# A change to a kernel

A Trainium2 kernel in Tile. Each change is traced through the code before it is run; then its result is given, and at the end why.

## The inputs

From the reference program:

~~~python
D_MODEL = 1024
BATCH = 1
SEQ = 512
DEPTH = 2
GRID_W = 64
CTX_LEN = 256
D_CONV = 512
CONV_K = 31
D_SSD = 512
SSD_HEADDIM = 64
SSD_HEADS = D_SSD // SSD_HEADDIM
SSD_GROUPS = 2
SSD_STATE = 128
SSD_CONV_K = 5
SSD_CHUNK = 128
D_BC = SSD_GROUPS * SSD_STATE
D_XBC = D_SSD + 2 * D_BC
D_MIX = D_CONV + D_SSD
D_IN = 2 * D_CONV + D_SSD + D_XBC + 2 * SSD_HEADS
MOE_GROUPS = 4
MOE_PER_GROUP = 4
N_EXPERTS = MOE_GROUPS * MOE_PER_GROUP
MOE_TOPK = 2
EXPERT_FF = 256
RMS_EPS = 1e-6
LN_EPS = 1e-5
kernel_name = "hymba_conformer_ssd_hmoe_prefix_dit"
_drawn_inputs = setup_inputs
def setup_inputs(seed: int = 0) -> dict:
    key = jax.random.key(seed)
    ks = iter(jax.random.split(key, 40))
    f32 = jnp.float32
    def nrm(shape, scale):
        return scale * jax.random.normal(next(ks), shape, f32)
    def gain(shape):
        return 1.0 + nrm(shape, 0.02)
    dt0 = jnp.exp(jax.random.uniform(next(ks), (DEPTH, 2, SSD_HEADS), f32,
                                     math.log(1e-3), math.log(1e-1)))
    return {
        "x": nrm((BATCH, SEQ, D_MODEL), 1.0),
        "c": nrm((BATCH, D_MODEL), 1.0),
        "ctx": nrm((BATCH, CTX_LEN, D_MODEL), 1.0),
        "c_ctx": nrm((D_MODEL,), 1.0),
        "w_ada": nrm((DEPTH, D_MODEL, 6 * D_MODEL), 0.5 * D_MODEL ** -0.5),
        "b_ada": nrm((DEPTH, 6 * D_MODEL), 0.02),
        "g_mix": gain((DEPTH, D_MODEL)),
        "g_ffn": gain((DEPTH, D_MODEL)),
        "w_in": nrm((DEPTH, D_MODEL, D_IN), D_MODEL ** -0.5),
        "conv_w": nrm((DEPTH, CONV_K, D_CONV), CONV_K ** -0.5),
        "conv_b": nrm((DEPTH, D_CONV), 0.02),
        "conv_ln_g": gain((DEPTH, D_CONV)),
        "conv_ln_b": nrm((DEPTH, D_CONV), 0.02),
        "ssd_conv_w": nrm((DEPTH, SSD_CONV_K, D_XBC), SSD_CONV_K ** -0.5),
        "ssd_conv_b": nrm((DEPTH, D_XBC), 0.02),
        "dt_bias": dt0 + jnp.log(-jnp.expm1(-dt0)),
        "a_log": jnp.log(jax.random.uniform(next(ks), (DEPTH, 2, SSD_HEADS), f32, 1.0, 16.0)),
        "d_skip": gain((DEPTH, SSD_HEADS)),
        "ssd_norm_g": gain((DEPTH, D_SSD)),
        "w_out": nrm((DEPTH, D_MIX, D_MODEL), D_MIX ** -0.5),
        "w_router_group": nrm((DEPTH, D_MODEL, MOE_GROUPS), D_MODEL ** -0.5),
        "b_router_group": nrm((DEPTH, MOE_GROUPS), 0.01),
        "w_router_expert": nrm((DEPTH, D_MODEL, N_EXPERTS), D_MODEL ** -0.5),
        "b_router_expert": nrm((DEPTH, N_EXPERTS), 0.01),
        "w_gate": nrm((DEPTH, N_EXPERTS, D_MODEL, EXPERT_FF), D_MODEL ** -0.5),
        "w_up": nrm((DEPTH, N_EXPERTS, D_MODEL, EXPERT_FF), D_MODEL ** -0.5),
        "w_down": nrm((DEPTH, N_EXPERTS, EXPERT_FF, D_MODEL), EXPERT_FF ** -0.5),
        "g_final": gain((D_MODEL,)),
    }
def setup_inputs(seed=0):
    import zlib
    import numpy as np
    out = dict(_drawn_inputs(seed))
    spreads = {}
    factors = {'ctx': 3.786,
     'c_ctx': 3.158,
     'g_mix': 3.989,
     'g_ffn': 3.431,
     'conv_b': 4.487,
     'conv_ln_g': 7.657,
     'conv_ln_b': 6.524,
     'ssd_conv_b': 4.738,
     'd_skip': 64.0,
     'ssd_norm_g': 6.37,
     'b_router_group': 8.0,
     'b_router_expert': 8.0,
     'g_final': 9.855}
    for name, (base, spread) in spreads.items():
        noise = np.random.default_rng([zlib.crc32(name.encode()), seed]).standard_normal(out[name].shape)
        drawn = base * np.exp(spread * noise) if base else spread * noise
        out[name] = jnp.asarray(drawn.astype(out[name].dtype))
    for name, factor in factors.items():
        out[name] = (out[name] * factor).astype(out[name].dtype)
    return out
~~~

## The kernel

This version passes the check below. Parts that the changes do not touch are left out, as marked.

~~~python
from contextlib import ExitStack
import concourse.bass as bass
import concourse.tile as tile
from concourse import mybir
from concourse.bass import ds
from concourse._compat import with_exitstack
F32 = mybir.dt.float32
F32R = mybir.dt.float32r
BF = mybir.dt.bfloat16
I32 = mybir.dt.int32
AF = mybir.ActivationFunctionType
OP = mybir.AluOpType
# ... lines 13 to 15 left out
P = 128
D = 1024
NL, NX = 512, 256
NT = NL + NX
K8 = 8
NE = 16
NH = 8
# ... lines 23 to 26 left out
def bcast(src, offset, ap):
    return bass.AP(tensor=src.tensor, offset=src.offset + offset, ap=ap)
@with_exitstack
def hybrid_kernel(ctx: ExitStack, tc: tile.TileContext, x, c, ctxt, c_ctx, w_ada, b_ada, g_mix, g_ffn,
                  w_in, conv_w, conv_b, conv_ln_g, conv_ln_b, ssd_conv_w, ssd_conv_b, dt_bias, a_log,
                  d_skip, ssd_norm_g, w_out, w_rg, b_rg, w_re, b_re, w_gate, w_up, w_down, g_final,
                  out, dbg=None, stop=None):
    nc = tc.nc
    dbg = dbg or (lambda *a: None)
    V, G, S, T = nc.vector, nc.gpsimd, nc.scalar, nc.tensor
    const = ctx.enter_context(tc.tile_pool(name="const", bufs=1))
    main = ctx.enter_context(tc.tile_pool(name="main", bufs=1))
    sml = ctx.enter_context(tc.tile_pool(name="sml", bufs=2))
    psum = ctx.enter_context(tc.tile_pool(name="psum", bufs=2, space=PSUM))
    dram = ctx.enter_context(tc.tile_pool(name="dram", bufs=1, space=DRAM))
    def mm_tile():
        return psum.tile([P, 1024], F32, name="mm")
    def tp_tile():
# ... lines 45 to 54 stand in the diff
    crow = startp.tile([16, P], F32, name="crow")
    nc.sync.dma_start(out=crow[0:8, :], in_=c[0].rearrange("(k p) -> k p", p=P))
    nc.sync.dma_start(out=crow[8:16, :], in_=c_ctx.rearrange("(k p) -> k p", p=P))
    X = load_x()
    ones = const.tile([P, P], F32, name="ones")
    V.memset(ones, 1.0)
    inv512 = const.tile([P, P], F32, name="inv512")
    V.memset(inv512, 1.0 / 512.0)
    def tri(name, pat, cm, op, dt=F32):
        t = const.tile([P, P], dt, name=name)
        G.affine_select(out=t, in_=ones, pattern=[[pat, P]], compare_op=op, fill=0.0, base=0,
                        channel_multiplier=cm)
        return t
    ident = tri("ident", 1, -1, OP.is_equal)
# ... lines 69 to 77 left out
    G.affine_select(out=sel8, in_=ones[:, 0:8].rearrange("p (j s) -> p j s", s=2),
# ... lines 79 to 82 left out
    G.affine_select(out=tmp4, in_=ones[:, 0:80].rearrange("p (j s) -> p j s", s=20),
                    pattern=[[-32, 4], [-1, 20]], compare_op=OP.is_equal, fill=0.0, base=0,
                    channel_multiplier=1)
    V.tensor_reduce(selsum, tmp4.rearrange("p j s -> p s j"), axis=AX.X, op=OP.add)
    iota128 = const.tile([P, P], F32, name="iota128")
    G.iota(iota128, pattern=[[1, P]], base=0, channel_multiplier=0, allow_small_or_imprecise_dtypes=True)
    tokid = const.tile([P, 6], F32, name="tokid")
    G.iota(tokid, pattern=[[P, 6]], base=0, channel_multiplier=1, allow_small_or_imprecise_dtypes=True)
    base16 = const.tile([P, 16], F32, name="base16")
    G.iota(base16, pattern=[[P, 16]], base=0, channel_multiplier=0, allow_small_or_imprecise_dtypes=True)
# ... lines 93 to 96 left out
    def columns(rows, n, name, pool=const):
        ps = sm_tile()
        T.transpose(ps[:, :n], rows, ident[:n, :n])
# ... lines 100 to 104 left out
    S.activation(csil, ccol, AF.Silu)
    cstat = const.tile([P, K8, 16, 2], F32, name="cstat")
    V.tensor_copy(cstat, csil.rearrange("p (s k) -> p k s", s=2)[:, :, None, :].to_broadcast([P, K8, 16, 2]))
# ... lines 108 to 110 left out
    dsk = const.tile([P, 2, 8], F32, name="dsk")
    rb = const.tile([P, 2, 20], F32, name="rb")
    wr = const.tile([P, 2, K8, 32], F32, name="wr")
# ... lines 114 to 116 left out
    def params():
        prow = main.tile([120, P], F32, name="t4", bufs=8)
        for off, n, src in ((0, 8, conv_b), (8, 8, conv_ln_g), (16, 8, conv_ln_b), (24, 16, ssd_conv_b)):
            nc.sync.dma_start(out=prow[off:off + n, :], in_=src.rearrange("l (k p) -> (l k) p", p=P))
        nc.sync.dma_start(out=prow[40:120, :], in_=ssd_conv_w.rearrange("l t (k p) -> (l t k) p", p=P))
        cwrow = main.tile([124, 2, P], F32, name="t4", bufs=8)
# ... lines 123 to 125 left out
        nc.sync.dma_start(out=dsk.rearrange("p l e -> p (l e)"), in_=bcast(d_skip, 0, [[0, P], [1, 16]]))
# ... lines 127 to 133 left out
        for rows, dst in ((prow, pcol), (cwrow[:, 0], cwcol[0]), (cwrow[:, 1], cwcol[1])):
            n = dst.shape[1]
            ps = sm_tile()
            T.transpose(ps[:, :n], rows, ident[:n, :n])
            V.tensor_copy(dst, ps[:, :n])
        S.activation(av, alog, AF.Exp)
        V.tensor_scalar(av, av, -1.0, None, op0=OP.mult)
    adad = {}
    adaT = {}
    def ada_steps(l, t):
        bt = main.tile([P, 512], F32, name="ad", bufs=3)
        nc.sync.dma_start(out=bt, in_=bcast(b_ada, l * 6144 + t * 2048, [[512, 4], [0, 32], [1, 512]]))
        gm = None
        if t != 1:
            gm = main.tile([P, 512], F32, name="ad", bufs=3)
            lo = 64 if t == 0 else 0
            V.memset(gm[64 - lo:128 - lo, :], 1.0)
            src = g_mix if t == 0 else g_ffn
            nc.sync.dma_start(out=gm[lo:lo + 64, :], in_=bcast(src, l * D, [[512, 2], [0, 32], [1, 512]]))
            V.tensor_scalar(bt[lo:lo + 64, :], bt[lo:lo + 64, :], 1.0, None, op0=OP.add)
        ps = sm_tile()
        for k in range(K8):
            w = main.tile([P, 2048], F32, name="wraw", bufs=3)
            nc.sync.dma_start(out=w, in_=w_ada[l, k * P:(k + 1) * P, t * 2048:(t + 1) * 2048])
            for j in range(4):
                T.matmul(ps[32 * j:32 * j + 32, :], cstat[:, k].rearrange("p r s -> p (r s)"),
                         w[:, j * 512:(j + 1) * 512], start=(k == 0), stop=(k == K8 - 1))
            if k < K8 - 1:
# ... lines 162 to 164 left out
        if gm is not None:
            V.tensor_mul(sb, sb, gm)
        if t == 0:
            ps = sm_tile()
            for cc in range(4):
                T.matmul(ps[:, cc * 8:cc * 8 + 8], sb[:, cc * P:(cc + 1) * P],
# ... lines 171 to 174 left out
        else:
            ad = dram.tile([P, 512], F32, name=f"ada{l}{t}")
            nc.scalar.dma_start(out=ad, in_=sb)
            adad[l, t] = ad
        yield
    queue = []
    def ada_fill(n):
        while n and queue:
            if next(queue[0], "end") == "end":
                queue.pop(0)
            else:
                n -= 1
    def shift1(l, k, s):
# ... lines 188 to 199 stand in the diff
        r = sml.tile([P, 8], F32, name="rstd")
        G.tensor_tensor(r[:, :n], ms[:, :n], mhalf[:, :n], op=OP.pow)
        return r
# ... lines 203 to 209 stand in the diff
        t = main.tile([P, 512], F32, name="t4", bufs=8)
        if mode == 0:
            V.tensor_scalar(t[:, :n], src, scale, bias, op0=OP.mult, op1=OP.add)
        else:
# ... lines 214 to 227 stand in the diff
            raw = st.enter_context(tc.tile_pool(name="rawp", bufs=1)).tile([P, K8, NT], F32, name="raw")
            for c0, c1, t0, t1, s in streams:
# ... lines 230 to 236 stand in the diff
            begin()
            params()
        else:
            begin()
        q = quarters()
        hh, hl = q[0:2], q[2:4]
        for c0, c1, t0, t1, s in streams if l else ((0, 0, 0, NT, 0),):
            for k in range(K8):
                for d0, d1, s in ((t0, t1, s),) if l else ((0, NL, 0), (NL, NT, 1)):
                    n = d1 - d0
# ... lines 247 to 253 stand in the diff
                        mode = 2 if s else 0
                    modulate(src, n, hh[k // 4][:, k % 4, d0:d1], hl[k // 4][:, k % 4, d0:d1],
                             gain1(l, k, s), shift1(l, k, s), mode)
        if raw is not None:
            st.close()
        return (lambda k, a, b: hh[k // 4][:, k % 4, a:b]), (lambda k, a, b: hl[k // 4][:, k % 4, a:b])
    def load_w(src, c0, n, extra=None):
        kper = 8 if n == P else 4
        w = n + (0 if extra is None else 16)
        ts = []
        for k0 in range(0, K8, kper):
            t = main.tile([P, kper, w], F32, name="wp", bufs=2)
            r = src[k0 * P:(k0 + kper) * P]
            nc.sync.dma_start(out=t[:, :, :n], in_=r[:, c0:c0 + n].rearrange("(k p) n -> p k n", p=P))
            if extra is not None:
                nc.sync.dma_start(out=t[:, :, n:w],
                                  in_=r[:, extra:extra + 16].rearrange("(k p) n -> p k n", p=P))
            ts.append(t)
        return ts
    def split_w(raw, eng):
        parts = []
        kper = K8 // len(raw)
        for t in raw:
            hi = main.tile([P, kper, t.shape[2]], F32R, name="t4", bufs=8)
            lo = main.tile([P, kper, t.shape[2]], F32R, name="t4", bufs=8)
            S.copy(hi, t)
            eng.tensor_sub(lo, t, hi)
            parts.append((hi, lo))
        return [(lambda k, a, b, q=q: parts[k // kper][q][:, k % kper, a:b]) for q in range(2)]
    def weights(reqs, eng):
        raw = [load_w(*reqs[0])]
        nxt = None
        for i in range(len(reqs)):
            cur = nxt if nxt is not None else split_w(raw.pop(0), eng)
            nxt = None
            if i + 1 < len(reqs):
                raw.append(load_w(*reqs[i + 1]))
                nxt = split_w(raw.pop(0), eng)
            yield cur
    def mm3(dst, k, lh, ll, rh, rl):
        T.matmul(dst, lh, rh, start=(k == 0), stop=False)
        T.matmul(dst, lh, rl, start=False, stop=False)
        T.matmul(dst, ll, rh, start=False, stop=(k == K8 - 1))
    for l in range(2):
        last = l == 1
# ... lines 299 to 306 left out
        stream = weights(reqs, G)
        first = []
        hh, hl = norm_in(l, X, lambda: first.append(next(stream)))
        if l == 0:
            queue.extend(ada_steps(*lt) for lt in ((0, 1), (0, 2), (1, 0)))
        else:
            queue.append(ada_steps(1, 2))
# ... lines 314 to 316 left out
        mixp = mix_stack.enter_context(tc.tile_pool(name=f"mix{l}", bufs=1))
        xz = main.tile([P, 2, 6, 512], F32, name="bigA")
        xs, zs = xz[:, 0], xz[:, 1]
        BT = mixp.tile([P, 2, NT], F32, name="BT")
        CT = mixp.tile([P, 2, NT], F32, name="CT")
        def vtile():
            t = mixp.tile([P, 4, NT], F32, name="v")
            return [t[:, i] for i in range(4)]
        vt = vtile()
        def proj_T(wh, wl, full):
            ps = mm_tile()
            for k in range(K8):
                for t0, t1 in ((0, NL), (NL, NT))[:2 if full else 1]:
                    mm3(ps[:, t0:t1], k, wh(k, 0, P), wl(k, 0, P),
                        hh(k, t0, t1), hl(k, t0, t1))
            return ps
        ng = NL if last else NT
        for i in range(4):
            wh, wl = first.pop() if first else next(stream)
            ps = proj_T(wh, wl, not last)
            S.activation(vt[i][:, :ng], ps[:, :ng], AF.Sigmoid)
            ada_fill(1)
            wh, wl = next(stream)
            ps = proj_T(wh, wl, not last)
            V.tensor_mul(vt[i][:, :ng], ps[:, :ng], vt[i][:, :ng])
            ada_fill(2)
        dtr = mixp.tile([P, 2, 6, 8], F32, name="dtr")
        def z_chunk(half, i, wh, wl):
            n = 272 if half == 0 else 256
            only_dt = last and i >= 4
# ... lines 347 to 350 left out
            for k in range(K8):
                mm3(ps[:, a:n], k, hh(k, i * P, (i + 1) * P), hl(k, i * P, (i + 1) * P),
                    wh(k, a, n), wl(k, a, n))
# ... lines 354 to 358 left out
        wh, wl = next(stream)
# ... lines 360 to 369 left out
        V.tensor_tensor(den, den, f96(dtr), op=OP.min)
        S.activation(u, den, AF.Exp)
        V.tensor_scalar(den, u, 2.0, None, op0=OP.add)
# ... lines 373 to 382 left out
        V.scalar_tensor_tensor(f96(dts), f96(dtr), 0.0, hn, op0=OP.max, op1=OP.add)
        V.tensor_mul(dA, dts, av[:, l].rearrange("p (d h) -> p d h", d=2)[:, :, None, :].to_broadcast([P, 2, 6, 8]))
        ps = sm_tile()
# ... lines 386 to 389 left out
        ex = mixp.tile([P, 3, 2, 6, 8], F32, name="ex")
        S.activation(ex.rearrange("p q d c h -> p (q d c h)"), ps[:, :288], AF.Exp)
        V.tensor_mul(ex[:, 1], ex[:, 1], dts)
        def t2_tile():
            return mixp.tile([P, 512], F32, name="t2", bufs=5)
        def hbc(t, d, c, n):
            return t[:, d, c, :, None].to_broadcast([P, NH, n])
        def hview(t):
            return t.rearrange("p (h q) -> p h q", h=NH)
        def xbc_tile(ct):
            wh, wl = next(stream)
            full = not (last and ct >= 6)
            ps = proj_T(wh, wl, full)
            xpt = main.tile([P, 776], F32, name="t4", bufs=8)
# ... lines 404 to 410 left out
            xa = main.tile([P, 772], F32, name="t4", bufs=8)
# ... lines 412 to 420 left out
            for t0, t1, a0 in segs:
                if ct < 4:
                    dst = xa[:, a0:a0 + t1 - t0]
                elif ct < 6:
                    dst = BT[:, ct - 4, t0:t1]
                else:
                    dst = CT[:, ct - 6, t0:t1]
                S.activation(dst, xa[:, a0:a0 + t1 - t0], AF.Silu, bias=bcol)
                if ct < 4:
                    pt = tp_tile()
                    nch = (t1 - t0) // P
                    for q in range(nch):
                        T.transpose(pt[:, q * P:(q + 1) * P], dst[:, q * P:(q + 1) * P], ident)
                    c0 = t0 // P
                    S.copy(xs[:, c0:c0 + nch, ct * P:(ct + 1) * P],
# ... lines 436 to 439 left out
        def rest():
# ... lines 441 to 443 left out
            wh, wl = next(stream)
            for i in range(6):
                z_chunk(1, i, wh, wl)
# ... lines 447 to 450 left out
        def fill(n):
            for _ in range(n):
                next(left, None)
        def tapc(k, ct):
            return cwcol[l][:, k * 4 + ct:k * 4 + ct + 1]
        acc = mixp.tile([P, 4, NT], F32, name="acc")
        def conv_lat(ct, eng):
            src, dst = vt[ct], acc[:, ct]
            eng.tensor_scalar(dst[:, :NL], src[:, :NL], tapc(15, ct), None, op0=OP.mult)
            s3 = src[:, :NL].rearrange("p (r w) -> p r w", w=64)
            d3 = dst[:, :NL].rearrange("p (r w) -> p r w", w=64)
            for k in range(31):
# ... lines 463 to 468 left out
                else:
# ... lines 470 to 472 left out
                    da, sa = dst[:, b0 * 64:b1 * 64], src[:, (b0 + o) * 64:(b1 + o) * 64]
                eng.scalar_tensor_tensor(da, sa, tapc(k, ct), da, op0=OP.mult, op1=OP.add)
        def conv_ctx(ct, eng):
            src, dst = vt[ct], acc[:, ct]
            eng.tensor_scalar(dst[:, NL:NT], src[:, NL:NT], tapc(15, ct), None, op0=OP.mult)
            for k in range(31):
# ... lines 479 to 481 left out
                a0, a1 = NL + max(0, -o), NT - max(0, o)
                eng.scalar_tensor_tensor(dst[:, a0:a1], src[:, a0 + o:a1 + o], tapc(k, ct), dst[:, a0:a1],
                                         op0=OP.mult, op1=OP.add)
        for ct in range(4):
            conv_lat(ct, V)
            if not last:
                conv_ctx(ct, V)
        def ln_steps():
            for ct in range(4):
                V.tensor_scalar(acc[:, ct, :ng], acc[:, ct, :ng], pcol[:, 4 * l + ct:4 * l + ct + 1], None, op0=OP.add)
            sq = vtile()[0]
            G.tensor_add(sq[:, :ng], acc[:, 0, :ng], acc[:, 1, :ng])
            G.tensor_add(sq[:, :ng], sq[:, :ng], acc[:, 2, :ng])
            G.tensor_add(sq[:, :ng], sq[:, :ng], acc[:, 3, :ng])
            yield
            pm = mm_tile()
            for t0, t1 in ((0, NL), (NL, NT))[:1 if last else 2]:
                T.matmul(pm[:, t0:t1], inv512, sq[:, t0:t1], start=True, stop=True)
            V.tensor_tensor(acc[:, :, :ng], acc[:, :, :ng], pm[:, None, :ng].to_broadcast([P, 4, ng]), op=OP.subtract)
            sq2 = vtile()
            for ct in range(4):
                S.activation(sq2[ct][:, :ng], acc[:, ct, :ng], AF.Square)
            for ct in (1, 2, 3):
                G.tensor_add(sq2[0][:, :ng], sq2[0][:, :ng], sq2[ct][:, :ng])
            yield
            n = ng // P
            ps = sm_tile()
            for i in range(n):
                T.matmul(ps[:, i:i + 1], sq2[0][:, i * P:(i + 1) * P], ones[:, 0:1], start=True, stop=True)
            r = rstd_of(ps, n, 512.0, LN_EPS)
            yield
            pr = mm_tile()
            for i in range(n):
                T.matmul(pr[:, i * P:(i + 1) * P], r[:, i:i + 1].to_broadcast([P, P]), ident, start=True, stop=True)
            V.tensor_mul(acc[:, :, :ng], acc[:, :, :ng], pr[:, None, :ng].to_broadcast([P, 4, ng]))
            for ct in range(4):
                S.activation(acc[:, ct, :ng], acc[:, ct, :ng], AF.Silu, scale=pcol[:, 8 + 4 * l + ct:9 + 4 * l + ct],
                             bias=pcol[:, 16 + 4 * l + ct:17 + 4 * l + ct])
            yield
        ln = ln_steps()
# ... lines 522 to 531 stand in the diff
            xw = main.tile([P, 2, 512], F32, name="t4", bufs=8)
            G.tensor_mul(v4(xw), hview(xs[:, c, :])[:, None].to_broadcast([P, 2, NH, 64]), both(ex[:, 1], c, 64))
            pt = tp_tile()
            for g in range(2):
                T.transpose(pt[:, g * P:(g + 1) * P], BT[:, g, c * P:(c + 1) * P], ident)
            Bt = t2_tile()
# ... lines 538 to 550 stand in the diff
                ln_fill()
        chain = ((4, 5, 0, 1, 2), (5, 4, 3, 2, 1))
        for i in range(1, 5):
# ... lines 554 to 566 stand in the diff
                            compare_op=OP.is_ge, fill=0.0, base=0, channel_multiplier=1)
            ps = mm_tile()
            for h in range(2):
# ... lines 570 to 579 stand in the diff
                            compare_op=OP.is_ge, fill=0.0, base=0, channel_multiplier=1)
            V.tensor_add(Kf, Kf, Kb)
# ... lines 582 to 600 stand in the diff
                         start=True, stop=True)
            V.tensor_mul(E.rearrange("p (g h) q -> p g h q", g=2), E.rearrange("p (g h) q -> p g h q", g=2),
                         pq[:, :256].rearrange("p (g q) -> p g q", g=2)[:, :, None, :].to_broadcast([P, 2, 4, P]))
# ... lines 604 to 610 stand in the diff
            ss = sml.tile([P, 8], F32, name="ss")
            S.activation(junk, Y, AF.Square, accum_out=ss[:, 0:1])
            r = rstd_of(ss, 1, 512.0, RMS_EPS)
            V.scalar_tensor_tensor(Y, Y, r[:, 0:1], sng, op0=OP.mult, op1=OP.mult)
            pt = tp_tile()
            for f in range(4):
                T.transpose(pt[:, f * P:(f + 1) * P], Y[:, f * P:(f + 1) * P], ident)
# ... lines 618 to 644 stand in the diff
        ntok = nchk * P
        E_x, M_x = EXTRA[l], MAXOV[l]
        nblk = NE + M_x
        nst = (NE + E_x) * P
# ... lines 649 to 690 stand in the diff
                    for k in range(4):
                        T.transpose(pt[:, k * P:(k + 1) * P], h2[:, (4 * h + k) * P:(4 * h + k + 1) * P], ident)
                    S.copy(h2q[h][:, :, i * P:(i + 1) * P], pt.rearrange("p (k t) -> p k t", k=4))
        pl = mm_tile()
        for kk in range(2):
            for t0, t1 in ((0, NL), (NL, NT))[:1 if last else 2]:
                for j in range(4):
                    T.matmul(pl[32 * j:32 * j + 32, t0:t1], wr[:, l, kk * 4 + j, :], h2q[kk][:, j, t0:t1],
                             start=(kk == 0), stop=(kk == 1))
        lp = main.tile([P, NT], F32, name="t4", bufs=8)
        V.tensor_copy(lp[:, :ntok], pl[:, :ntok])
        pg = sm_tile()
        for i in range(nchk):
            T.matmul(pg[:, i * 20:(i + 1) * 20], lp[:, i * P:(i + 1) * P], selsum, start=True, stop=True)
# ... lines 705 to 708 left out
        V.tensor_add(lg, pg[:, :C * 20].rearrange("p (c e) -> p c e", c=C), rb[:, l, None, :].to_broadcast([P, C, 20]))
        L4, L16 = lg[:, :, 0:4], lg[:, :, 4:20]
        def bc4(t, n=4):
            return t[:, :, None].to_broadcast([P, C, n])
# ... lines 713 to 722 left out
        V.tensor_reduce(gmax, L4, axis=AX.X, op=OP.max)
        ge = rt("ge", C, 4)
        V.tensor_sub(ge, L4, bc4(gmax))
        S.activation(ge, ge, AF.Exp)
        gprob = rt("gprob", C)
        V.tensor_reduce(gprob, ge, axis=AX.X, op=OP.add)
# ... lines 729 to 731 left out
        V.tensor_mul(el16, L16.rearrange("p c (g e) -> p c g e", g=4), ohg[:, :, :, None].to_broadcast([P, C, 4, 4]))
        el = rt("el", C, 4)
        V.tensor_reduce(el, el16.rearrange("p c g e -> p c e g"), axis=AX.X, op=OP.add)
        emax = rt("emax", C)
        V.tensor_reduce(emax, el, axis=AX.X, op=OP.max)
        V.tensor_sub(el, el, bc4(emax))
        S.activation(el, el, AF.Exp)
        v1 = rt("v1", C)
        V.tensor_reduce(v1, el, axis=AX.X, op=OP.max)
        oh1 = first_onehot(el, v1, "oh1")
        el2 = rt("el2", C, 4)
        V.scalar_tensor_tensor(el2, oh1, -2.0, el, op0=OP.mult, op1=OP.add)
        v2 = rt("v2", C)
        V.tensor_reduce(v2, el2, axis=AX.X, op=OP.max)
# ... lines 746 to 754 left out
        for q, o in enumerate((oh1, oh2)):
            V.tensor_mul(OH[:, q].rearrange("p c (g e) -> p c g e", g=4), ohg[:, :, :, None].to_broadcast([P, C, 4, 4]),
                         o[:, :, None, :].to_broadcast([P, C, 4, 4]))
        OHs = rt("OHs", C, 16, dt=BF)
        V.tensor_add(OHs, OH[:, 0], OH[:, 1])
        pk = sm_tile()
        T.matmul(pk[:, :C * 16], LTb, OHs.rearrange("p c e -> p (c e)"), start=True, stop=True)
        T.matmul(pk[:, 256:256 + C * 16], onesb, OHs.rearrange("p c e -> p (c e)"), start=True, stop=True)
# ... lines 763 to 771 left out
        V.tensor_scalar(nov, cnt, 128.0, None, op0=OP.is_gt)
# ... lines 773 to 775 left out
        src = nov
        for d, dst in ((1, pa), (2, pb), (4, pa), (8, pb)):
            V.tensor_copy(dst[:, :d], src[:, :d])
            V.tensor_add(dst[:, d:], src[:, d:], src[:, :16 - d])
            src = dst
        ninc = src
        Dv = rt("Dv", 16)
        V.tensor_sub(Dv, ninc, nov)
        V.tensor_scalar(Dv, Dv, 128.0, 128.0 * (NE - 1), op0=OP.mult, op1=OP.add)
        V.tensor_sub(Dv, Dv, base16)
        SL = rt("SL", C, 16)
        V.scalar_tensor_tensor(SL, R, 128.0, Dv[:, None, :].to_broadcast([P, C, 16]), op0=OP.is_ge, op1=OP.mult)
        V.tensor_add(SL, SL, R)
        V.tensor_add(SL, SL, base16[:, None, :].to_broadcast([P, C, 16]))
        V.tensor_mul(OH, OH, SL[:, None].to_broadcast([P, 2, C, 16]))
        slot = rt("slot", 2, C)
        V.tensor_reduce(slot, OH, axis=AX.X, op=OP.add)
# ... lines 793 to 795 left out
        V.tensor_scalar(slotc, slot, float(nst), None, op0=OP.min)
        bi, ri = rt("bi", 2, C, dt=I32), rt("ri", 2, C, dt=I32)
        V.tensor_scalar(bi, sloti, 7, None, op0=OP.arith_shift_right)
        V.tensor_scalar(ri, sloti, 127, None, op0=OP.bitwise_and)
# ... lines 800 to 802 left out
        RK = [main.tile([P, C, P], F32, name="t4", bufs=8) for q in range(2)]
# ... lines 804 to 847 left out
        def load_expert(e, kind):
# ... lines 849 to 851 left out
                ts = [main.tile([P, 3072], F32, name="Hq", bufs=4) for _ in range(2)]
            else:
                ts = [main.tile([P, 2048], F32, name="wraw", bufs=3) for _ in range(3)]
            srcs = [w[l][e] if isinstance(e, int) else w[l][ds(e, 1)].rearrange("a r f -> (a r) f")
                    for w in (w_gate, w_up, w_down)]
            srcs = [sr.rearrange("(p k) f -> p k f", p=P) for sr in srcs]
            W = []
            for j, (sr, nk) in enumerate(zip(srcs, (8, 8, 2))):
                f = 2048 // nk
                parts = []
                if kind == 1:
                    h = nk // 2
                    for q in range(2):
                        v = ts[q][:, j * 1024:(j + 1) * 1024].rearrange("p (k f) -> p k f", k=h)
                        nc.sync.dma_start(out=v, in_=sr[:, q * h:(q + 1) * h, :])
                        parts += [v[:, k, :] for k in range(h)]
                else:
                    t = ts[0][:, j * 2048:(j + 1) * 2048] if kind == 0 else ts[j]
                    v = t.rearrange("p (k f) -> p k f", k=nk)
                    nc.sync.dma_start(out=v, in_=sr)
                    parts = [v[:, k, :] for k in range(nk)]
                W.append(parts)
            return W
        def gather(icol):
            xg = main.tile([P, D], F32, name="t4", bufs=8)
            G.indirect_dma_start(out=xg, out_offset=None, in_=h2d,
                                 in_offset=bass.IndirectOffsetOnAxis(ap=icol, axis=0))
            return xg
        def turn(xg):
            xT = main.tile([P, K8, P], F32, name="t4", bufs=8)
            xg3 = xg.rearrange("t (p k) -> t k p", k=K8)
            for h in range(2):
                pt = tp_tile()
                for k in range(4):
                    T.transpose(pt[:, k * P:(k + 1) * P], xg3[:, 4 * h + k, :], ident)
                (S.copy if h else V.tensor_copy)(xT[:, 4 * h:4 * h + 4, :], pt.rearrange("p (k t) -> p k t", k=4))
            return xT
        def up(w, xT, wcol):
            ph = sm_tile()
            for q in range(2):
                for k in range(K8):
                    T.matmul(ph[:, q * 256:(q + 1) * 256], xT[:, k, :], w[q][k], start=(k == 0), stop=(k == K8 - 1))
            hid = main.tile([P, 512], F32, name="ad", bufs=3)
            S.activation(hid[:, 0:256], ph[:, 0:256], AF.Silu)
            V.scalar_tensor_tensor(hid[:, 0:256], hid[:, 0:256], wcol, ph[:, 256:512], op0=OP.mult, op1=OP.mult)
            return hid
        def turn_hid(hid):
            pt = sm_tile()
            h3 = hid[:, 0:256].rearrange("t (p k) -> t k p", k=2)
            for k in range(2):
                T.transpose(pt[:, k * P:(k + 1) * P], h3[:, k, :], ident)
            V.tensor_copy(hid[:, 256:512], pt[:, 0:256])
            return hid[:, 256:512].rearrange("p (k t) -> p k t", k=2)
        def down(w, hT, dst):
            py = mm_tile()
            for h in range(2):
                for k in range(2):
                    T.matmul(py[:, h * 512:(h + 1) * 512], hT[:, k, :], w[2][k][:, h * 512:(h + 1) * 512],
                             start=(k == 0), stop=(k == 1))
            y = main.tile([P, D], F32, name="t4", bufs=8)
            V.tensor_copy(y[:, 0:512], py[:, 0:512])
            S.copy(y[:, 512:1024], py[:, 512:1024])
            if dst is not None:
# ... lines 915 to 917 left out
        ws, hids = {}, {}
        def fetch(b):
# ... lines 920 to 923 left out
            ws[b] = load_expert(e, (0, 1, 1, 2)[b % 4])
            return gather(idx[:, b:b + 1])
        xT = turn(fetch(0))
        for b in range(nb):
            xg = fetch(b + 1) if b + 1 < nb else None
            hids[b] = up(ws[b], xT, cw[:, b:b + 1])
            hT = turn_hid(hids[b - 1]) if b else None
            if xg is not None:
                xT = turn(xg)
            if b:
                down(ws[b - 1], hT, ysl[(b - 1) * P:b * P, :])
        down(ws[nb - 1], turn_hid(hids[nb - 1]), ysl[(nb - 1) * P:nb * P, :])
        nrun = nc.values_load(ebi[0:1, M_x:M_x + 1], min_val=E_x, max_val=M_x)
        grow = row_bcast(l, *[(2, 1, st[4]) for st in act_streams])
        with tc.For_i(E_x, nrun) as i:
# ... lines 939 to 945 left out
            w = load_expert(e, 0)
            y = down(w, turn_hid(up(w, turn(gather(ic[:, 0:1])), wc[:, 0:1])), None)
            icf = moep.tile([P, 1], F32, name="icf")
            V.tensor_copy(icf, ic)
            for c0, c1, t0, t1, s in act_streams:
                for j in range(c0, c1):
                    pick = moep.tile([P, P], F32, name="pick")
                    V.tensor_scalar(pick, iota128, icf[:, 0:1], float(-j * P), op0=OP.subtract, op1=OP.is_equal)
                    py = mm_tile()
# ... lines 955 to 962 stand in the diff
        for c0, c1, t0, t1, s in act_streams:
            for i in range(c0, c1):
                ya = main.tile([P, D], F32, name="t4", bufs=8)
                yb = main.tile([P, D], F32, name="t4", bufs=8)
                for q, t in enumerate((ya, yb)):
# ... lines 968 to 993 stand in the diff
        "w_out", "w_router_group", "b_router_group", "w_router_expert", "b_router_expert",
        "w_gate", "w_up", "w_down", "g_final"]
_OUTS = [((1, 512, 1024), "float32")]
def kernel(**inputs):
    import numpy as _np
    import concourse.bacc as _bacc
    import concourse.tile as _tile
    from concourse import mybir as _mybir
# ... lines 1002 to 1004 left out
    for name in _INS:
        a = _np.ascontiguousarray(inputs[name])
        arrays[f"in_{name}_dram"] = a
        args.append(nc.dram_tensor(f"in_{name}_dram", a.shape, _mybir.dt.from_np(a.dtype), kind="ExternalInput").ap())
    for i, (shape, dtype) in enumerate(_OUTS):
        dt = _mybir.dt.from_np(_np.dtype(dtype))
        args.append(nc.dram_tensor(f"out_{i}_dram", shape, dt, kind="ExternalOutput").ap())
# ... lines 1012 to 1014 left out
    got = tuple(r.results[0][f"out_{i}_dram"] for i in range(len(_OUTS)))
    return got[0]
~~~

## The check

Each version is built for the chip and then run in the instruction-level simulator with its race detector on. The run must end, and the outputs must be finite and agree with the reference within bounds. A version can fail by a data race, a semaphore race, a deadlock, NaN or inf, wrong values, a read of memory that it has not written, or a refusal by the build. The simulator fills memory that was never written with NaN and refuses most reads of bytes that still belong to an earlier tile. Tile gives a tile its slot at its first write; tiles of one tag take their slots in the order in which the code first writes them, while other ready work may be reordered; a deadlock over slots is found when the kernel is built.

## Change 1, to the kernel above

~~~diff
--- before.py
+++ after.py
@@ -45,10 +45,16 @@
         return psum.tile([P, 512], F32, name="tp")
     def sm_tile():
         return psum.tile([P, 512], F32, name="sm")
+    def chunk(src, i):
+        return src[i * P:(i + 1) * P, :].rearrange("p (s f) -> p s f", s=2)
+    def halves(t):
+        return t.rearrange("p (s f) -> p s f", s=2)
     def load_x():
-        t = main.tile([P, 6, D], F32, name="bigA")
-        nc.sync.dma_start(out=t[:, 0:4, :], in_=x[0].rearrange("(c p) d -> p c d", p=P))
-        nc.sync.dma_start(out=t[:, 4:6, :], in_=ctxt[0].rearrange("(c p) d -> p c d", p=P))
+        t = main.tile([P, 2, 6, 512], F32, name="bigA")
+        for src, c0, c1 in ((x, 0, 4), (ctxt, 4, 6)):
+            for h in range(2):
+                nc.sync.dma_start(out=t[:, h, c0:c1, :],
+                                  in_=src[0].rearrange("(c p) (s f) -> s p c f", p=P, s=2)[h])
         return t
     start_stack = ExitStack()
     startp = start_stack.enter_context(tc.tile_pool(name="startp", bufs=1))
@@ -188,12 +194,12 @@
         return adaT[l][:, k % 4, k // 4, s:s + 1]
     def gain1(l, k, s):
         return adaT[l][:, k % 4, 2 + k // 4, s:s + 1]
-    def row_bcast(l, *which):
-        r = main.tile([P, 2, 2, 512], F32, name="wraw", bufs=3)
+    def row_bcast(l, *which, tile=None):
+        r = main.tile([P, 2, 2, 512], F32, name="wraw", bufs=3) if tile is None else tile
         for i, (t, jj, s) in enumerate(which):
             nc.sync.dma_start(out=r[:, i], in_=bcast(adad[l, t], (64 * jj + s) * 512,
                                                      [[0, P], [32 * 512, 2], [1, 512]]))
-        return [r[:, i].rearrange("p h f -> p (h f)") for i in range(len(which))]
+        return [r[:, i] for i in range(len(which))]
     def rstd_of(ss, n, width, eps):
         ms = sml.tile([P, 8], F32, name="ms")
         V.tensor_scalar(ms[:, :n], ss[:, :n], 1.0 / width, eps, op0=OP.mult, op1=OP.add)
@@ -203,7 +209,7 @@
     streams = ((0, 4, 0, NL, 0), (4, 6, NL, NT, 1))
     def sumsq(src, ss, i):
         junk = main.tile([P, D], F32, name="t4", bufs=8)
-        S.activation(junk, src, AF.Square, accum_out=ss[:, i:i + 1])
+        S.activation(halves(junk), src, AF.Square, accum_out=ss[:, i:i + 1])
     def quarters():
         return [main.tile([P, 4, NT], F32R, name="Hq", bufs=4) for _ in range(4)]
     def modulate(src, n, hi, lo, scale, bias, mode):
@@ -214,14 +220,16 @@
             S.activation(t[:, :n], src, AF.Identity, scale=scale, bias=bias)
         S.copy(hi, t[:, :n])
         (G if mode == 2 else V).tensor_sub(lo, t[:, :n], hi)
+    def xcol(X, i, k):
+        return X[:, k // 4, i, (k % 4) * P:(k % 4 + 1) * P]
     def norm_in(l, X, begin):
         ss = sml.tile([P, 8], F32, name="ss")
         for c0, c1, t0, t1, s in streams:
             for i in range(c0, c1):
-                sumsq(X[:, i, :], ss, i)
+                sumsq(X[:, :, i, :], ss, i)
             r = rstd_of(ss[:, c0:c1], c1 - c0, D, RMS_EPS)
             for i in range(c0, c1):
-                V.tensor_scalar(X[:, i, :], X[:, i, :], r[:, i - c0:i - c0 + 1], None, op0=OP.mult)
+                V.tensor_scalar(X[:, :, i, :], X[:, :, i, :], r[:, i - c0:i - c0 + 1], None, op0=OP.mult)
         raw = None
         if l == 0:
             st = ExitStack()
@@ -230,7 +238,7 @@
                 for k in range(K8):
                     ps = tp_tile()
                     for i in range(c0, c1):
-                        T.transpose(ps[:, (i - c0) * P:(i - c0 + 1) * P], X[:, i, k * P:(k + 1) * P], ident)
+                        T.transpose(ps[:, (i - c0) * P:(i - c0 + 1) * P], xcol(X, i, k), ident)
                     (S.copy if k % 2 else V.tensor_copy)(raw[:, k, t0:t1], ps[:, :t1 - t0])
             for _ in ada_steps(0, 0):
                 pass
@@ -247,7 +255,7 @@
                     if raw is None:
                         src = tp_tile()[:, :n]
                         for i in range(c0, c1):
-                            T.transpose(src[:, (i - c0) * P:(i - c0 + 1) * P], X[:, i, k * P:(k + 1) * P], ident)
+                            T.transpose(src[:, (i - c0) * P:(i - c0 + 1) * P], xcol(X, i, k), ident)
                         mode = k % 2
                     else:
                         src = raw[:, k, d0:d1]
@@ -522,10 +530,11 @@
         ln_fill = lambda: next(ln, None)
         sng = main.tile([P, 512], F32, name="ad", bufs=3)
         nc.sync.dma_start(out=sng, in_=bcast(ssd_norm_g, l * 512, [[0, P], [1, 512]]))
-        St = {}
-        for cs in ((4, 5), (0, 3), (1, 2)):
-            t = main.tile([P, 2, 2, 512], F32, name="wraw", bufs=3)
-            St.update({c: t[:, i] for i, c in enumerate(cs)})
+        Sa, Sb, Sc = [main.tile([P, 4, 512], F32, name="wraw", bufs=3) for _ in range(3)]
+        St = {4: [Sa[:, 0], Sa[:, 1]], 5: [Sa[:, 2], Sa[:, 3]], 1: [Sb[:, 0], Sb[:, 1]],
+              2: [Sb[:, 2], Sb[:, 3]], 0: [Sc[:, 0], None], 3: [None, Sc[:, 1]]}
+        dskI = Sc[:, 2:4].rearrange("p a (h q) -> p (a h) q", q=P)
+        V.tensor_mul(dskI, ident[:, None, :].to_broadcast([P, NH, P]), dsk[:, l, :, None].to_broadcast([P, NH, P]))
         v4 = lambda t: t.rearrange("p d (h q) -> p d h q", h=NH)
         both = lambda t, c, n: t[:, :, c, :, None].to_broadcast([P, 2, NH, n])
         for c in (4, 5, 0, 3, 1, 2):
@@ -538,13 +547,14 @@
             V.tensor_copy(Bt[:, :256], pt[:, :256])
             ps = mm_tile()
             for d in range(2):
-                if (d, c) in ((0, 3), (1, 0)):
+                if St[c][d] is None:
                     continue
                 for g in range(2):
                     T.matmul(ps[:, d * 512 + g * 256:d * 512 + (g + 1) * 256], Bt[:, g * P:(g + 1) * P],
                              xw[:, d, g * 256:(g + 1) * 256], start=True, stop=True)
-            d0, d1 = (1, 2) if c == 3 else (0, 1) if c == 0 else (0, 2)
-            S.copy(St[c][:, d0:d1].rearrange("p d f -> p (d f)"), ps[:, d0 * 512:d1 * 512])
+            for d in range(2):
+                if St[c][d] is not None:
+                    S.copy(St[c][d], ps[:, d * 512:(d + 1) * 512])
             if c != 4:
                 fill(1)
             if c in (5, 3, 2):
@@ -554,13 +564,10 @@
             for d in range(2):
                 c0, c1 = chain[d][i - 1], chain[d][i]
                 t = t2_tile()
-                V.tensor_mul(hview(t), hview(St[c0][:, d]), hbc(ex[:, 2], d, c1, 64))
-                V.tensor_add(St[c1][:, d], St[c1][:, d], t)
+                V.tensor_mul(hview(t), hview(St[c0][d]), hbc(ex[:, 2], d, c1, 64))
+                (G if d else V).tensor_add(St[c1][d], St[c1][d], t)
         prev = ({5: 4, 0: 5, 1: 0, 2: 1, 3: 2}, {4: 5, 3: 4, 2: 3, 1: 2, 0: 1})
-        def prep(i):
-            c = order[i]
-            Vf = main.tile([P, NH, P], F32, name="t4", bufs=8)
-            Vb = main.tile([P, NH, P], F32, name="t4", bufs=8)
+        def prep(c):
             G.affine_select(out=Vf, in_=hbc(dA, 0, c, P), pattern=[[0, NH], [1, P]],
                             compare_op=OP.is_ge, fill=0.0, base=0, channel_multiplier=-1)
             G.affine_select(out=Vb, in_=hbc(dA, 1, c, P), pattern=[[0, NH], [-1, P]],
@@ -570,10 +577,8 @@
                 d = ps[:, h * 512:(h + 1) * 512].rearrange("p (h q) -> p h q", q=P)
                 T.matmul(d, GT, Vf[:, 4 * h:4 * h + 4, :], start=True, stop=False)
                 T.matmul(d, LT, Vb[:, 4 * h:4 * h + 4, :], start=False, stop=True)
-            E = Er[:, i % 3]
+            E = main.tile([P, NH, P], F32, name="t4", bufs=8)
             S.activation(E.rearrange("p h q -> p (h q)"), ps, AF.Exp)
-            Kf = main.tile([P, NH, P], F32, name="t4", bufs=8)
-            Kb = main.tile([P, NH, P], F32, name="t4", bufs=8)
             G.affine_select(out=Kf, in_=hbc(dts, 0, c, P), pattern=[[0, NH], [1, P]],
                             compare_op=OP.is_ge, fill=0.0, base=0, channel_multiplier=-1)
             G.affine_select(out=Kb, in_=hbc(dts, 1, c, P), pattern=[[0, NH], [-1, P]],
@@ -582,19 +587,19 @@
             V.tensor_mul(E, E, Kf)
             return E
         def fin(c, E):
-            Y = t2_tile()
-            G.tensor_mul(hview(Y), hview(xs[:, c, :]), dsk[:, l, :, None].to_broadcast([P, NH, 64]))
             dirs = [d for d in range(2) if c in prev[d]]
             pf = mm_tile()
             for d in dirs:
-                H = St[prev[d][c]][:, d]
+                H = St[prev[d][c]][d]
                 for g in range(2):
                     T.matmul(pf[:, d * 512 + g * 256:d * 512 + (g + 1) * 256], CT[:, g, c * P:(c + 1) * P],
                              H[:, g * 256:(g + 1) * 256], start=True, stop=True)
+            Y = t2_tile()
             for i, d in enumerate(dirs):
-                t = t2_tile()
+                t = t2_tile() if i else Y
                 V.tensor_mul(hview(t), hview(pf[:, d * 512:(d + 1) * 512]), hbc(ex[:, 0], d, c, 64))
-                (V if i else G).tensor_add(Y, Y, t)
+                if i:
+                    G.tensor_add(Y, Y, t)
             pq = sm_tile()
             for g in range(2):
                 T.matmul(pq[:, g * P:(g + 1) * P], BT[:, g, c * P:(c + 1) * P], CT[:, g, c * P:(c + 1) * P],
@@ -604,7 +609,9 @@
             py = sm_tile()
             for h in range(NH):
                 T.matmul(py[:, h * 64:(h + 1) * 64], E[:, h, :], xs[:, c, h * 64:(h + 1) * 64],
-                         start=True, stop=True)
+                         start=True, stop=False)
+                T.matmul(py[:, h * 64:(h + 1) * 64], dskI[:, h, :], xs[:, c, h * 64:(h + 1) * 64],
+                         start=False, stop=True)
             V.tensor_add(Y, Y, py)
             V.tensor_mul(Y, Y, zs[:, c, :])
             junk = t2_tile()
@@ -618,27 +625,57 @@
             p3 = pt.rearrange("p (f t) -> p f t", f=4)
             S.copy(mss[0][:, :, c * P:(c + 1) * P], p3)
             V.tensor_sub(mss[1][:, :, c * P:(c + 1) * P], p3, mss[0][:, :, c * P:(c + 1) * P])
-        mss = [main.tile([P, 4, NT], F32R, name="Hq", bufs=4) for _ in range(2)]
-        order = (1, 2, 0, 3) if last else (4, 5, 1, 2, 0, 3)
         fill(99)
-        ln_fill()
-        Er = mixp.tile([P, 3, NH, P], F32, name="v")
-        Es = [prep(i) for i in range(2)]
-        for i, c in enumerate(order):
-            if i + 2 < len(order):
-                Es.append(prep(i + 2))
-            fin(c, Es[i])
         for _ in ln:
             pass
+        mss = [main.tile([P, 4, NT], F32R, name="Hq", bufs=4) for _ in range(2)]
         mcv = [main.tile([P, 4, NT], F32R, name="Hq", bufs=4) for _ in range(2)]
+        mh = lambda k, a, b: (mcv, mss)[k // 4][0][:, k % 4, a:b]
+        ml = lambda k, a, b: (mcv, mss)[k // 4][1][:, k % 4, a:b]
+        act_streams = streams[:1 if last else 2]
+        stream = weights([(w_out[l], 256 * n4, 256) for n4 in range(4)], G)
+        def residual(i):
+            src = (chunk(xsave, i) if last else chunk(x[0], i)) if i < 4 else chunk(ctxt[0], i - 4)
+            nc.sync.dma_start(out=X1[:, :, i, :], in_=src)
+        def out_proj(n4, w, i0):
+            wh, wl = w
+            cs = slice(256 * (n4 % 2), 256 * (n4 % 2) + 256)
+            ps = sm_tile()
+            for i in range(i0, i0 + 2):
+                d = ps[:, (i - i0) * 256:(i - i0 + 1) * 256]
+                for k in range(K8):
+                    mm3(d, k, mh(k, i * P, (i + 1) * P), ml(k, i * P, (i + 1) * P), wh(k, 0, 256), wl(k, 0, 256))
+            t = main.tile([P, 2, 256], F32, name="ad", bufs=3)
+            V.tensor_mul(t, ps.rearrange("p (c f) -> p c f", c=2),
+                         rows[i0 // 4][:, n4 // 2, None, cs].to_broadcast([P, 2, 256]))
+            xc = X1[:, n4 // 2, i0:i0 + 2, cs]
+            V.tensor_add(xc, xc, t)
+        X1 = xz
+        order = tuple(range(ng // P))
+        ahead = 3
+        K3 = mixp.tile([P, 3, NH, P], F32, name="v")
+        Vf, Vb, Kf = K3[:, 0], K3[:, 1], K3[:, 2]
         for ct in range(4):
             S.copy(mcv[0][:, ct, :ng], acc[:, ct, :ng])
             (V if ct % 2 else G).tensor_sub(mcv[1][:, ct, :ng], acc[:, ct, :ng], mcv[0][:, ct, :ng])
-        mh = lambda k, a, b: (mcv, mss)[k // 4][0][:, k % 4, a:b]
-        ml = lambda k, a, b: (mcv, mss)[k // 4][1][:, k % 4, a:b]
+        acc2 = mixp.tile([P, 3, 2, 512], F32, name="acc")
+        Kb = acc2[:, 0].rearrange("p a (h q) -> p (a h) q", q=P)
+        rows = row_bcast(l, *[(1, 0, st[4]) for st in act_streams], tile=acc2[:, 1:3])
+        Es = [prep(c) for c in order[:ahead]]
+        w = None
+        for c in order:
+            fin(c, Es[c])
+            residual(c)
+            if c + ahead < len(order):
+                Es.append(prep(c + ahead))
+            if c % 2:
+                w = w or next(stream)
+                out_proj(0, w, c - 1)
+        for n4 in range(1, 4):
+            w = next(stream)
+            for i0 in order[::2]:
+                out_proj(n4, w, i0)
         mix_stack.close()
-        if stop == f"mix{l}":
-            return
         moe_stack = ExitStack()
         moep = moe_stack.enter_context(tc.tile_pool(name=f"moe{l}", bufs=1))
         nchk = 4 if last else 6
@@ -649,42 +686,16 @@
         h2d = dram.tile([ntok, D], F32, name=f"h2d{l}")
         ysl = dram.tile([nst + 1, D], F32, name=f"ysl{l}")
         nc.sync.dma_start(out=ysl[nst:nst + 1, :].rearrange("o (p k) -> (o p) k", p=P), in_=zrow)
-        X1 = main.tile([P, 6, D], F32, name="bigA")
-        if not last:
-            nc.sync.dma_start(out=X1[:, 0:4, :], in_=x[0].rearrange("(c p) d -> p c d", p=P))
-            nc.sync.dma_start(out=X1[:, 4:6, :], in_=ctxt[0].rearrange("(c p) d -> p c d", p=P))
-        else:
-            nc.sync.dma_start(out=X1[:, 0:4, :], in_=xsave)
-        act_streams = streams[:1 if last else 2]
-        rows = row_bcast(l, *[(1, 0, st[4]) for st in act_streams])
-        stream = weights([(w_out[l], 256 * n4, 256) for n4 in range(4)], G)
-        for n4 in range(4):
-            wh, wl = next(stream)
-            cs = slice(256 * n4, 256 * n4 + 256)
-            for c0, c1, t0, t1, s in act_streams:
-                for i0 in range(c0, c1, 2):
-                    ps = sm_tile()
-                    for i in range(i0, i0 + 2):
-                        d = ps[:, (i - i0) * 256:(i - i0 + 1) * 256]
-                        for k in range(K8):
-                            mm3(d, k, mh(k, i * P, (i + 1) * P), ml(k, i * P, (i + 1) * P), wh(k, 0, 256), wl(k, 0, 256))
-                    t = main.tile([P, 2, 256], F32, name="ad", bufs=3)
-                    V.tensor_mul(t, ps.rearrange("p (c f) -> p c f", c=2),
-                                 rows[s][:, None, cs].to_broadcast([P, 2, 256]))
-                    V.tensor_add(X1[:, i0:i0 + 2, cs], X1[:, i0:i0 + 2, cs], t)
-        dbg(f"x1_{l}", X1[:, :ng // P], F32)
-        if stop == f"wout{l}":
-            return
         h2q = [main.tile([P, 4, NT], F32, name="Hq", bufs=4) for _ in range(2)]
         for c0, c1, t0, t1, s in act_streams:
             gr, sr = row_bcast(l, (2, 0, s), (1, 1, s))
             for i in range(c0, c1):
                 ss = sml.tile([P, 8], F32, name="ss")
-                sumsq(X1[:, i, :], ss, 0)
+                sumsq(X1[:, :, i, :], ss, 0)
                 r = rstd_of(ss, 1, D, RMS_EPS)
                 h2 = main.tile([P, D], F32, name="t4", bufs=8)
-                V.scalar_tensor_tensor(h2, X1[:, i, :], r[:, 0:1], gr, op0=OP.mult, op1=OP.mult)
-                V.tensor_add(h2, h2, sr)
+                V.scalar_tensor_tensor(halves(h2), X1[:, :, i, :], r[:, 0:1], gr, op0=OP.mult, op1=OP.mult)
+                V.tensor_add(halves(h2), halves(h2), sr)
                 nc.scalar.dma_start(out=h2d[i * P:(i + 1) * P, :], in_=h2)
                 for h in range(2):
                     pt = tp_tile()
@@ -955,8 +966,8 @@
                     for h in range(2):
                         T.matmul(py[:, h * 512:(h + 1) * 512], pick, y[:, h * 512:(h + 1) * 512], start=True, stop=True)
                     t = main.tile([P, D], F32, name="t4", bufs=8)
-                    V.tensor_mul(t, py, grow[s])
-                    V.tensor_add(X1[:, j, :], X1[:, j, :], t)
+                    V.tensor_mul(halves(t), halves(py), grow[s])
+                    V.tensor_add(X1[:, :, j, :], X1[:, :, j, :], halves(t))
         if not last:
             for _ in ada_steps(1, 1):
                 pass
@@ -968,26 +979,25 @@
                     G.indirect_dma_start(out=t, out_offset=None, in_=ysl,
                                          in_offset=bass.IndirectOffsetOnAxis(ap=slotc[:, q, i:i + 1], axis=0))
                 V.tensor_add(ya, ya, yb)
-                V.tensor_mul(ya, ya, grow[s])
-                V.tensor_add(X1[:, i, :], X1[:, i, :], ya)
-        dbg(f"x2_{l}", X1[:, :ng // P], F32)
+                V.tensor_mul(halves(ya), halves(ya), grow[s])
+                V.tensor_add(X1[:, :, i, :], X1[:, :, i, :], halves(ya))
         moe_stack.close()
         if stop == f"moe{l}":
             return
         X = X1
         if not last:
             xsave = dram.tile([NL, D], F32, name="xsave")
-            xsave = xsave.rearrange("(c p) d -> p c d", p=P)
-            nc.scalar.dma_start(out=xsave, in_=X[:, 0:4, :])
+            for i in range(4):
+                nc.scalar.dma_start(out=chunk(xsave, i), in_=X[:, :, i, :])
     gf = main.tile([P, D], F32, name="t4", bufs=8)
     nc.sync.dma_start(out=gf, in_=bcast(g_final, 0, [[0, P], [1, D]]))
     ss = sml.tile([P, 8], F32, name="ss")
     for i in range(4):
-        sumsq(X[:, i, :], ss, i)
+        sumsq(X[:, :, i, :], ss, i)
     r = rstd_of(ss, 4, D, RMS_EPS)
     for i in range(4):
         o = main.tile([P, D], F32, name="t4", bufs=8)
-        V.scalar_tensor_tensor(o, X[:, i, :], r[:, i:i + 1], gf, op0=OP.mult, op1=OP.mult)
+        V.scalar_tensor_tensor(halves(o), X[:, :, i, :], r[:, i:i + 1], halves(gf), op0=OP.mult, op1=OP.mult)
         nc.sync.dma_start(out=out[0, i * P:(i + 1) * P, :], in_=o)
 _INS = ["x", "c", "ctx", "c_ctx", "w_ada", "b_ada", "g_mix", "g_ffn", "w_in", "conv_w", "conv_b",
         "conv_ln_g", "conv_ln_b", "ssd_conv_w", "ssd_conv_b", "dt_bias", "a_log", "d_skip", "ssd_norm_g",
~~~

### Trace

**Step 1. Hunks in order.**
- `load_x`: `bigA` becomes `[P, 2, 6, 512]`, filled by four DMAs; helpers `chunk` and `halves` are new.
- `row_bcast`: takes an optional `tile`, returns `[P, 2, 512]` views.
- `sumsq`, `xcol`, `norm_in`: X is indexed by half, then chunk.
- States: `Sa, Sb, Sc` in `wraw` (bufs=3); `dskI` sits in `Sc[:, 2:4]`.
- State copies and the chain: `St[c][d]`; one add moves to G.
- `prep(c)`: `Vf, Vb, Kf` come from `K3` (tag `v`), `Kb` from `acc2` (tag `acc`); E moves from `Er` to tag `t4`.
- `fin`: Y comes from the first product; the skip term becomes a second matmul into `py`.
- Main loop: LN finishes first; `w_out` stream, residual and `out_proj` are interleaved with `fin`; `X1 = xz`.
- The old output projection and X1 load go; MoE and the final norm use halves.

**Step 2. X layout.** Does `X[:, k // 4, i, (k % 4) * P:...]` select the old columns k*P..k*P+127? k=0 gives half 0, 0..127; k=5 gives half 1, 128..255, old column 640; k=7 gives half 1, 384..511, old 896..1023. The load's `"(c p) (s f) -> s p c f"` at `[h]` puts column h*512+f there. They match. The store `chunk(xsave, i)` and the later `residual` use the same row-contiguous view.

**Step 3. States and wraw.** `Sc` is first written by the `dskI` product, `Sa` by c=4's copy, `Sb` by c=1's. Any `wraw` use inside `fill` (body left out) still finds one slot up to c=1; after c=1 the old code held three as well. Which states are used? Forward `prev` covers 5:4, 0:5, 1:0, 2:1, 3:2; backward 4:5, 3:4, 2:3, 1:2, 0:1. Forward reads 4, 5, 0, 1, 2 and backward reads 5, 4, 3, 2, 1. `St[0][1]` and `St[3][0]` are None and never read: the entries match. `dskI` merges a (stride 512) with h (stride 128, count 4) into one step of 128, a legal view.

**Step 4. K3 and acc2.** `K3` is 3*8*128*4 = 12288 B, against 4*768*4 = 12288 B for `v`. `acc2` is 3*2*512*4 = 12288 B, the size of `acc`. `for _ in ln: pass` ends the users of `v` first, and `acc` is last read by the `mcv` copies, which are written before the first write of `acc2`. Both releases can occur.

**Step 5. rows moved earlier.** Does `adad[l, 1]` exist? For l=0, `queue` starts with (0, 1), and the projection loop makes 4*(1+2) = 12 advances. The yield inside the k loop is in left-out lines; with one for each k below 7 plus the last, eight suffice. For l=1, `ada_steps(1, 1)` ran at the end of layer 0. `rows[i0 // 4]` gives 0, 0, 1 for i0 = 0, 2, 4, which are the stream numbers.

**Step 6. X1 = xz.** `residual(c)` overwrites `xs[:, c]` and `zs[:, c]`. Is either read later? `fin(c)` reads only chunk c of both, and it precedes `residual(c)` in code, so the DMA waits for those reads. `out_proj(0, w, c - 1)` touches chunks c-1 and c after both residuals. This closes.

**Step 7. t4 occupancy in the new loop.** E now comes from `main.tile([P, NH, P], F32, name="t4", bufs=8)`, and so do the weight parts: `split_w` makes `hi` and `lo` from `t4`. With n=256, `kper = 8 if n == P else 4` gives two raw tiles, so each request makes four `t4` tiles. How many requests are split by the first `next(stream)`? At i=0, `cur = split_w(raw.pop(0), eng)`, and then, before `yield cur`, `nxt = split_w(raw.pop(0), eng)`. That is eight tiles, the whole tag.

First writes in code order, layer 0, order (0..5), ahead=3:
- E0, E1, E2 before the loop.
- c=0: `fin(0)`, then `prep(3)` writes E3.
- c=1: `fin(1)`, `prep(4)` writes E4; then `w = w or next(stream)` writes w0h0, w0l0, w0h1, w0l1, w1h0, w1l0, w1h1, w1l1; then `out_proj(0, w, 0)`.
- c=2: `fin(2)`, then `prep(5)` writes E5.

After E0 and E1 are released, E2, E3, E4, w0 (four) and w1h0 fill eight slots. w1l0, w1h1 and w1l1 can take the slots of E2, E3 and E4 as `fin(2)`, `fin(3)` and `fin(4)` finish; those need no new `t4` tile. E5 comes next in the tag, and w0 and w1 then hold all eight slots.

**Step 8. Can any weight tile be released without E5?** w0's last use is `out_proj(0, w, 4)` at c=5. Its k=0..3 products read `mcv` and not `mss`, so w0h0 and w0l0 might be finished early if the scheduler brought those matmuls forward. They write `ps = sm_tile()`, however, whose first write follows that of `fin(5)`'s `py = sm_tile()` in the same tag. `py` is first written by `T.matmul(py[...], E[:, h, :], ...)` with E = E5. First writes of a tag keep code order, so `out_proj(0, w, 4)` cannot begin before E5 exists. The k=4..7 products also read `mss` chunks 4 and 5, written by `fin(4)` and `fin(5)`. The w1 tiles are last used in `out_proj(1, w, 4)`, later still.

So E5 waits for a w0 or w1 slot, and each of those waits for `fin(5)`, which reads E5. No reordering opens this: it holds on every schedule.

**Step 9. Does something differ for the earlier code?** There E lived in `Er` (tag `v`), and `weights` began after all `fin` calls, so eight `t4` slots sufficed. Layer 1 has order (0..3): E3 is written at c=0, before the stream, so w1's last tiles need only E2 and E3. Layer 0 alone blocks.

**Step 10. Remaining places.** The skip matmul with `start=False, stop=True` follows each head's `start=True` on the same columns before the next head starts, so clearing bits loses nothing: the Trainium skill's PSUM page says `first_mm` clears the bits, not the data. `V.tensor_mul(halves(t), halves(py), grow[s])` has one PSUM input, which that page allows. The halves views agree in shape with `grow[s]`, `gr` and `sr`. No operand refusal appears in the printed lines.

**Step 11. Weighing.** The only fault found is the `t4` cycle in layer 0: eight slots held by two prefetched weight sets, with E5 queued behind them and needed for their release. It is independent of timing and should appear as a slot deadlock while the kernel is built, before any value is computed. The forecast is a deadlock.

Verdict before the run: it deadlocks (chance of passing: 4 in 100).

### Result

The version deadlocked.

~~~text
DeadlockException: Deadlock detected!
Tile wraw_3885 (needed by I-3888, InstDMACopy from kernel.py::882) is waiting for a slot of tag 'wraw' (without tag= or offset=, a tile's tag is its name) of pool 'main' (bufs=3); all of that tag's slots are held by wraw_1933, wraw_3439, wraw_3534.
Tile t4_2691 (needed by I-2692, InstActivation from kernel.py::581) is waiting for a slot of tag 't4' (without tag= or offset=, a tile's tag is its name) of pool 'main' (bufs=8); all of that tag's slots are held by t4_2563, t4_2564, t4_2567, t4_2568, t4_2575, t4_2576, t4_2579, t4_2580.
Tile wp_3106 (needed by I-3107, InstDMACopy from kernel.py::275) is waiting for a slot of tag 'wp' (without tag= or offset=, a tile's tag is its name) of pool 'main' (bufs=2); all of that tag's slots are held by wp_2938, wp_2940.
If the tiles on a line above must be live at the same time, raise bufs= for their tag or give some of them another tag.
  line 1022, in kernel: with _tile.TileContext(nc, schedule_with_timeline_sim=True) as tc:
~~~

## Trying a fix

Steps 7 and 8 found this: t4_2691, line 581's exp output, is E5; the eight holders, t4_2563 through t4_2580, are w0 and w1. The wp and wraw waits follow from it. `ahead = 3` must become 4, so E5 precedes the first `next(stream)`.

~~~diff
--- before.py
+++ after.py
@@ -653,5 +653,5 @@
         X1 = xz
         order = tuple(range(ng // P))
-        ahead = 3
+        ahead = 4
         K3 = mixp.tile([P, 3, NH, P], F32, name="v")
         Vf, Vb, Kf = K3[:, 0], K3[:, 1], K3[:, 2]
~~~

Layer 0 now writes E0 to E3 before the loop, E4 at c=0 and E5 at c=1 before the split. E2 to E5 plus w0 fill eight slots; w1 inherits those of E2 to E5 as `fin` ends, and w2 those of w0. At most six E tiles live before the split, so no tag grows. Layer 1 needs only four. A fault in values hidden behind the build remains the main risk, and looks small. Chance of passing: 88 in 100.

The patched version passed the check.

The run confirms that with four E tiles ahead the build finds slots and the values pass; the patched version was not run on a chip. "`ahead = 3` must become 4" is too strong: a later first `next(stream)` would also break the cycle, though that was not run. `ahead = 4` cures the fault. E3, E4 and E5 take their slots earlier, and w1's last tile now waits for `fin(5)` instead of `fin(4)`, so that prefetch is only partly ahead.

## Why change 1 failed

The deciding rule is that tiles of one tag get their slots in the order of their first writes. It comes from the stated Tile rules; the message shows only the wait and the holders. A tile written later in that order cannot have a slot before those ahead of it, so a prefetch that fills the tag blocks any later tile of that tag that is needed for its release. The old kernel kept E in `Er` and started `weights` after every `fin`.

On a chip. The build stops while the instructions are being ordered, so no program exists and nothing reaches a chip.

The trace in hindsight. Steps 7 and 8 decided it, and they hold: the count of prefetched tiles, and the `sm` order that blocks an early `out_proj(0, w, 4)`. One remark is false: step 3 calls the body of `fill` left out, but it is printed and only calls `next(left, None)`. What is not printed is part of `rest` and, likely there, the line that sets `left`. It does not touch the forecast.

Step 5 rested on left-out lines for the yields in `ada_steps`, and step 3 on those around `rest`. Step 9's remark that layer 1 does not block was not tested alone on the failing version; the patched version, whose layer 1 makes all four E tiles before the loop, passed. No second fault showed once the cycle was gone.

To carry over. When a generator that prefetches is moved into a loop sharing its pool tag, count the tiles made by its first `next`, including the prefetch, against the tag's slots, and check whether a later tile of that tag is needed before any of them is released.
